# A change to a kernel

A Trainium2 kernel in Tile. Each change is traced through the code before it is run; then its result is given, and at the end why.

## The inputs

From the reference program:

~~~python
D_MODEL = 1024
BATCH = 1
SEQ = 512
DEPTH = 2
GRID_W = 64
CTX_LEN = 256
HEAD_DIM = 64
N_HEADS = D_MODEL // HEAD_DIM
HEADS_A = N_HEADS // 2
HEADS_B = N_HEADS - HEADS_A
GQA_GROUP = 4
KV_A = HEADS_A // GQA_GROUP
KV_B = HEADS_B // GQA_GROUP
WINDOW = 128
Q_BLOCK = 128
HEADS_C = D_MODEL // (2 * HEAD_DIM)
FFN_HIDDEN = ((8 * D_MODEL // 3 + 255) // 256) * 256
ROPE_THETA = 10000.0
EPS = 1e-6
NEG_INF = -1e30
N_EVEN = (DEPTH + 1) // 2
N_ODD = DEPTH // 2
EVEN_IN = (HEADS_A + 2 * KV_A + HEADS_B + 2 * KV_B) * HEAD_DIM
EVEN_OUT = (HEADS_A + HEADS_B) * HEAD_DIM
ODD_IN = 3 * 2 * HEADS_C * HEAD_DIM
ODD_OUT = HEADS_C * 2 * HEAD_DIM
kernel_name = "hybrid_dit_window_axial_diff_prefix"
_drawn_inputs = setup_inputs
def setup_inputs(seed: int = 0) -> dict:
    key = jax.random.key(seed)
    ks = jax.random.split(key, 26)
    f32 = jnp.float32
    def nrm(k, shape, s):
        return jax.random.normal(k, shape, f32) * s
    def gain(k, shape):
        return 1.0 + 0.02 * jax.random.normal(k, shape, f32)
    D, F, d = D_MODEL, FFN_HIDDEN, HEAD_DIM
    return {
        "x": nrm(ks[0], (BATCH, SEQ, D), 1.0),
        "c": nrm(ks[1], (BATCH, D), 1.0),
        "ctx": nrm(ks[2], (BATCH, CTX_LEN, D), 1.0),
        "c_ctx": nrm(ks[3], (D,), 1.0),
        "mod_w": nrm(ks[4], (DEPTH, D, 6 * D), 0.5 * D ** -0.5),
        "mod_b": nrm(ks[5], (DEPTH, 6 * D), 0.02),
        "norm_mix_w": gain(ks[6], (DEPTH, D)),
        "norm_ffn_w": gain(ks[7], (DEPTH, D)),
        "ev_w_in": nrm(ks[8], (N_EVEN, D, EVEN_IN), D ** -0.5),
        "ev_w_out": nrm(ks[9], (N_EVEN, EVEN_OUT, D), EVEN_OUT ** -0.5),
        "ev_qn_a": gain(ks[10], (N_EVEN, d)),
        "ev_kn_a": gain(ks[11], (N_EVEN, d)),
        "ev_qn_b": gain(ks[12], (N_EVEN, d)),
        "ev_kn_b": gain(ks[13], (N_EVEN, d)),
        "ev_sink_a": nrm(ks[14], (N_EVEN, HEADS_A), 0.5),
        "od_w_in": nrm(ks[15], (N_ODD, D, ODD_IN), D ** -0.5),
        "od_w_out": nrm(ks[16], (N_ODD, ODD_OUT, D), ODD_OUT ** -0.5),
        "od_qn": gain(ks[17], (N_ODD, d)),
        "od_kn": gain(ks[18], (N_ODD, d)),
        "od_lq1": nrm(ks[19], (N_ODD, d), 0.1),
        "od_lk1": nrm(ks[20], (N_ODD, d), 0.1),
        "od_lq2": nrm(ks[21], (N_ODD, d), 0.1),
        "od_lk2": nrm(ks[22], (N_ODD, d), 0.1),
        "od_subln": gain(ks[23], (N_ODD, 2 * d)),
        "ffn_w_in": nrm(ks[24], (DEPTH, D, 2 * F), D ** -0.5),
        "ffn_w_out": nrm(ks[25], (DEPTH, F, D), F ** -0.5),
    }
def setup_inputs(seed=0):
    import zlib
    import numpy as np
    out = dict(_drawn_inputs(seed))
    spreads = {}
    factors = {'norm_mix_w': 8.0,
     'norm_ffn_w': 6.625,
     'ev_qn_a': 8.0,
     'ev_kn_a': 8.0,
     'ev_qn_b': 8.0,
     'ev_kn_b': 8.0,
     'ev_sink_a': 8.0,
     'od_qn': 8.0,
     'od_kn': 8.0,
     'od_lq1': 8.0,
     'od_lk1': 8.0,
     'od_lq2': 37.516,
     'od_lk2': 8.0,
     'od_subln': 197.35}
    for name, (base, spread) in spreads.items():
        noise = np.random.default_rng([zlib.crc32(name.encode()), seed]).standard_normal(out[name].shape)
        drawn = base * np.exp(spread * noise) if base else spread * noise
        out[name] = __import__('jax').numpy.asarray(drawn.astype(out[name].dtype))
    for name, factor in factors.items():
        out[name] = (out[name] * factor).astype(out[name].dtype)
    return out
~~~

## The kernel

This version passes the check below. Parts that the changes do not touch are left out, as marked.

~~~python
import math
from contextlib import ExitStack
import numpy as np
import concourse.bass as bass
import concourse.tile as tile
from concourse import mybir
from concourse._compat import with_exitstack
F32 = mybir.dt.float32
F32R = mybir.dt.float32r
BF16 = mybir.dt.bfloat16
AF = mybir.ActivationFunctionType
ALU = mybir.AluOpType
AX = mybir.AxisListType
AP = bass.AP
P = 128
D = 1024
KT = D // P
SEQ = 512
CTX = 256
NT = (SEQ + CTX) // P
NTX = SEQ // P
TOK = SEQ + CTX
HD = 64
FFN = 2816
NF = FFN // P
EPS = 1e-6
NEG = -1e30
GRID_W = 64
THETA = 10000.0
CTX_FIRST = (4, 5, 0, 1, 2, 3)
# ... lines 31 to 37 stand in the diff
C_N = C_S4 + 4
def swap_pairs(ap):
    dims = [list(d) for d in ap.ap]
    step, n = dims[-1]
    return AP(ap.tensor, ap.offset + step, dims[:-1] + [[2 * step, n // 2], [-step, 2]])
# ... lines 43 to 48 left out
def backbone(es: ExitStack, tc: tile.TileContext, x, c, ctx, c_ctx, mod_w, mod_b, norm_mix_w, norm_ffn_w,
# ... lines 50 to 53 left out
    PSUM = bass.MemoryType.PSUM
    cp = es.enter_context(tc.tile_pool(name="cp", bufs=1))
    keep = es.enter_context(tc.tile_pool(name="keep", bufs=1))
    small = es.enter_context(tc.tile_pool(name="small", bufs=6))
    dram = es.enter_context(tc.tile_pool(name="dram", bufs=1, space=bass.MemoryType.DRAM))
    p_1 = es.enter_context(tc.tile_pool(name="p_1", bufs=1, space=PSUM))
    def score_banks():
        return tc.tile_pool(name="p_sc", bufs=2, space=PSUM, reuse_waits="tile")
    def block_banks():
        return tc.tile_pool(name="p_fb", bufs=2, space=PSUM, reuse_waits="tile")
    sc_pool = score_banks()
    p_sc = sc_pool.__enter__()
    turn = {"acc": 0, "tr": 0, "sum": 0}
    marks = {}
    def mark(ins):
        marks[ins.ins.engine] = ins.ins
        return ins
    def behind_marks():
        stack = ExitStack()
        for ins in marks.values():
            stack.enter_context(tc.issue_after(ins))
        return stack
    def phase_pool(name, side="left"):
        return tc.tile_pool(name=name, bufs=1, side=side, reuse_waits="tile")
    class Pool:
        def __init__(self, name, side="left"):
            self.cm = phase_pool(name, side)
            self.pool = self.cm.__enter__()
        def close(self):
            self.cm.__exit__(None, None, None)
    def raw_tile(shape, name):
        return keep.tile(shape, F32, name=name, tag="raw", bufs=2)
    def acc_tile(name, n=512, one=None):
        if one is None:
            one = turn["acc"] = 1 - turn["acc"]
        return p_1.tile([P, 512], F32, name=name, tag=f"acc{one}")[:, :n]
    def tr_tile(name, shape, dt=F32, one=None):
        if one is None:
            one = turn["tr"] = 1 - turn["tr"]
        return p_1.tile(shape, dt, name=name, tag=f"tr{one}")
# ... lines 94 to 98 left out
    rows = start.pool.tile([48, P], F32, name="rows")
    nc.scalar.dma_start(rows[0:8, :], c.rearrange("o (k p) -> (o k) p", p=P))
    nc.scalar.dma_start(rows[8:16, :], c_ctx.rearrange("(k p) -> k p", p=P))
    nc.scalar.dma_start(rows[16:32, :], norm_mix_w.rearrange("l (k p) -> (l k) p", p=P))
    nc.scalar.dma_start(rows[32:48, :], norm_ffn_w.rearrange("l (k p) -> (l k) p", p=P))
# ... lines 104 to 116 left out
    nc.scalar.activation(rows[0:16, :], rows[0:16, :], AF.Silu)
    pcol = tr_tile("pcol", [P, 48])
    nc.tensor.transpose(pcol, rows, ident[0:48, 0:48])
    cols = cp.tile([P, 48], F32, name="cols")
    nc.vector.tensor_copy(cols, pcol)
# ... lines 122 to 127 left out
    nc.vector.tensor_copy(s_pad[:, :, 0:2], cols[:, 0:16].rearrange("p (i k) -> p k i", i=2))
    sel2 = cst[:, C_S2:C_S2 + 2]
    def rsqrt(ss, n, inv, tag):
        r = small.tile([P, n], F32, name="rs_" + tag, tag="rs_" + tag)
        nc.gpsimd.tensor_scalar(r, ss, inv, EPS, ALU.mult, ALU.add)
        nc.gpsimd.tensor_tensor(r, r, neghalf[:, :n], ALU.pow)
# ... lines 134 to 144 stand in the diff
            w = new_tile([P, kp, width], "modw")
# ... lines 146 to 157 stand in the diff
        for b in range(nb):
            nc.tensor.transpose(pt[:, b, :], r[:, b * P:(b + 1) * P], ident)
        sums = small.tile([P, nb, 2], F32, name="modsum", tag="modsum", bufs=2)
        nc.vector.tensor_reduce(sums, pt.rearrange("p b (j c) -> p b c j", j=4)[:, :, 0:2, :], AX.X, ALU.add)
        add_mod(l, part, k0, k1, sums, 2)
    def mod_chunks_by_pool(chunks, pool):
        width = 256
        all_accs = []
        for l, part, n, streams in chunks:
            c0 = part * D + n * width
            accs = [pool.tile([P, width], F32, name="ma", tag="ma", bufs=4) for _ in range(streams)]
            for pc in range(2):
                w = pool.tile([P, 4, width], F32, name="modw", tag="mw", bufs=2)
                nc.sync.dma_start(
                    w, mod_w[l, pc * 4 * P:(pc + 1) * 4 * P, c0:c0 + width].rearrange("(j p) n -> p j n", p=P))
                for i, acc in reversed(list(enumerate(accs))):
                    pr = pool.tile([P, 4, width], F32, name="modp", tag="mp", bufs=1) if i else w
                    for k in range(4):
                        kk = 8 * i + 4 * pc + k
                        if i:
                            nc.gpsimd.tensor_scalar(pr[:, k], w[:, k], cols[:, kk:kk + 1], 1.0, ALU.mult, ALU.mult)
                        else:
                            nc.scalar.activation(pr[:, k], w[:, k], AF.Copy, scale=cols[:, kk:kk + 1])
                    nc.gpsimd.tensor_add(pr[:, 0:2], pr[:, 0:2], pr[:, 2:4])
                    if pc == 0:
                        nc.gpsimd.tensor_add(acc, pr[:, 0], pr[:, 1])
                    else:
# ... lines 185 to 190 stand in the diff
                             tile_position=(0, 32 * j))
# ... lines 192 to 197 stand in the diff
                             start=True, stop=True)
        i = 0
        for l, part, n, streams in chunks:
            add_mod(l, part, 2 * n, 2 * n + 2, ps[:, :, i:i + streams], streams)
            i += streams
    def add_mod(l, part, k0, k1, ps, streams):
        mc = modc[l][:, part, k0:k1, 0:streams]
        nc.vector.tensor_tensor(mc, ps, bc(bcol[:, l, part, k0:k1], 2, streams), ALU.add)
        if part in (1, 4):
            f = 0 if part == 1 else 1
            w0 = 16 + 16 * f + 8 * l
            nc.vector.scalar_tensor_tensor(aff[l][:, f, k0:k1, 0:streams], mc, 1.0,
                                           bc(cols[:, w0 + k0:w0 + k1], 2, streams), ALU.add, ALU.mult)
    def gate_row(l, part, i, pool, bank=None):
        ps = tr_tile("gps", [KT, P])
        nc.tensor.transpose(ps, modc[l][:, part, :, i], ident)
        row = small.tile([KT, P], F32, name="grow", tag="grow", bufs=2)
        nc.vector.tensor_copy(row, ps)
        mem = dram.tile([KT, P], F32, name="gmem", tag="gmem", bufs=2)
        nc.sync.dma_start(mem, row)
        g = pool.tile([P, D], F32, name=f"g{i}", tag=f"g{i}")
        nc.sync.dma_start(g, dram_rows(mem.rearrange("k p -> (k p)")))
        return g
    hT = [[keep.tile([P, KT, SEQ], F32R, name=f"hT{j}", tag=f"hT{j}"), None] for j in range(2)]
    def ctx_room(shape, dtype, name):
        return [keep.tile(shape, dtype, name=f"{name}{j}", tag=f"hTc{j}") for j in range(2)]
    def open_ctx():
        for j, new in enumerate(ctx_room([P, KT, TOK - SEQ], F32R, "hTc")):
            hT[j][1] = new
    open_ctx()
    def cols_T(j, s0, s1):
        return hT[j][0][:, :, s0:s1] if s1 <= SEQ else hT[j][1][:, :, s0 - SEQ:s1 - SEQ]
    def tile_T(j, t):
        return cols_T(j, t * P, (t + 1) * P)
    def norm_steps(t, xt, l, f, pool, tags=(("nh", 2), ("nhc", 2)), room=None):
        i = 0 if t < NTX else 1
        h, hc = room or (pool.tile([P, KT, P], F32, name=name, tag=tag, bufs=n)
# ... lines 235 to 238 left out
        r = rsqrt(ss, 1, 1.0 / D, "n")
        nc.gpsimd.tensor_scalar(h, xt, r, 1.0, ALU.mult, ALU.mult)
        yield
# ... lines 242 to 257 left out
        for _ in norm_steps(*args, **kw):
# ... lines 259 to 262 left out
        for c0 in range(0, n, m):
            c = (*[slice(None)] * (len(raw.shape) - 1), slice(c0, c0 + m))
            nc.gpsimd.tensor_sub(lo[c], raw[c], hi[c])
    def unit(pool, views, shape, bufs, name, sub=None, new_tile=raw_tile):
        raw = new_tile(shape, name + "r")
# ... lines 268 to 278 left out
    def load_x(t, back=False):
# ... lines 280 to 335 left out
    def rotate(raw, nq, nk, t, w, tb, pool):
# ... lines 337 to 344 left out
        parts = [p for p in ((0, 0, nq), (1, nq, nk)) if p[2]]
# ... lines 346 to 365 left out
    def residual(xt, ps, g, n, pool=None, eng=nc.vector, rb=2):
# ... lines 367 to 375 left out
    def weights0(b, wp, sub, new_tile=raw_tile):
        qc, kc, vc = ((b * 256, 512 + 64 * b, 640 + 64 * b) if b < 2 else
                      (768 + (b - 2) * 256, 1280 + 64 * (b - 2), 1408 + 64 * (b - 2)))
        ws = []
# ... lines 380 to 388 left out
    def in_proj0(b, ws, tabs, wp, st, qp):
# ... lines 390 to 393 left out
        late = None
        yield qs, kT, vv
        for t in CTX_FIRST:
# ... lines 397 to 412 left out
            def late(t=t, qd=qd, kd=kd):
# ... lines 414 to 426 left out
    def attend0(b, t, state, o_t, sink, negsink, mp):
# ... lines 428 to 447 left out
        for hp in range(2):
# ... lines 449 to 451 left out
            for hh in range(2):
                sc = p_sc.tile([P, 1024], F32, name="sc", tag="sc")
# ... lines 454 to 489 left out
        wide = mp.tile([P, 2, P], F32, name="wide", tag="wide")
# ... lines 491 to 520 left out
    def in_proj1(h, tabs, wp, st, wh, qp):
        wc, tb = tabs
        ws = []
# ... lines 524 to 533 left out
        late = None
        yield qs, kT, vv
        for t in CTX_FIRST:
# ... lines 537 to 557 left out
            def late(t=t, nq=nq, qd=qd if nq else None, kd=kd):
# ... lines 559 to 575 left out
    def attend1(h, t, state, o_t, nlam, subln, mp):
# ... lines 577 to 580 left out
        for a in range(2):
            sc = p_sc.tile([P, 1024], F32, name="sc", tag="sc")
# ... lines 583 to 618 left out
    def out_units(new_block, new_down, w_out):
        for k in range(KT):
            raw = raw_tile([P, D], "wor")
            nc.sync.dma_start(raw, w_out[0, k * P:(k + 1) * P, :])
            if k < KT // 2:
                u = []
                for c in range(2):
                    part = raw[:, c * 512:(c + 1) * 512]
# ... lines 627 to 636 left out
    class OutProj:
        def __init__(self, l, units, o_t, xs):
            self.l, self.units, self.ws, self.o_t, self.xs, self.g = l, units, [], o_t, xs, {}
        def gates(self, streams, pool, bank=None):
# ... lines 641 to 663 left out
        def some(self, ps, t, n, ks, first, last):
            ohi, olo = tile_T(0, t), tile_T(1, t)
            for k in ks:
                w = self.ws[k]
# ... lines 668 to 670 left out
                self.at = nc.tensor.matmul(ps, olo[:, k, :], a, start=False, stop=k == last)
        def begin(self, t, n, bank, ks=range(KT)):
            ps = acc_tile("ops", one=bank)
            self.some(ps, t, n, ks, ks[0], None)
            return ps
        def end(self, ps, t, n, ks, pool=None, add=nc.vector):
            self.some(ps, t, n, ks, None, ks[-1])
            residual(self.xs[t], ps, self.g[0 if t < NTX else 1], n, pool, add, 1)
        def sum(self, t, n, bank=None, pool=None, add=nc.vector, ks=range(KT)):
            ps = acc_tile("ops", one=bank)
            self.some(ps, t, n, ks, ks[0], ks[-1])
            residual(self.xs[t], ps, self.g[0 if t < NTX else 1], n, pool, add, 1)
        def sums(self, t, bank=None, pool=None, add=nc.vector, order=(range(KT), range(KT))):
            for n in range(2):
                self.sum(t, n, bank, pool, add, order[n])
        def last_sums(self, t):
            ohi, olo = tile_T(0, t), tile_T(1, t)
            ps = p_sc.tile([P, 1024], F32, name="ops", tag="sc")
            for k in range(KT):
                for x, j, q in ((ohi, 0, 0), (ohi, 1, 1), (olo, 0, 2)):
                    for n in range(2):
                        c = slice(n * 512, (n + 1) * 512)
                        nc.tensor.matmul(ps[:, c], x[:, k, :], self.ws[k][n][j],
                                         start=k == 0 and q == 0, stop=k == KT - 1 and q == 2)
            for n in range(2):
                residual(self.xs[t], ps[:, n * 512:(n + 1) * 512], self.g[0 if t < NTX else 1], n)
    chain = {}
    class Pinned:
        def __init__(self, eng):
            self.eng = eng
        def __getattr__(self, name):
            op = getattr(self.eng, name)
            def issue(*args, **kw):
                with tc.issue_after(chain[self.eng]) if self.eng in chain else ExitStack():
                    ins = op(*args, **kw)
                chain[self.eng] = ins.ins
                return ins
            return issue
    def ffn_by_blocks(l, xs, p_fb, new_blocks, new_down, fp, wr, rooms, done, ctx_part=None):
        half = KT // 2
        cols = SEQ // 2
        wf = ffn_w_in[l]
# ... lines 713 to 722 stand in the diff
            return raws
        def block():
            return [new_blocks(z) for z in "hl"]
        def halves(raw, a=nc.scalar, v=nc.vector):
            hi, lo = block()
# ... lines 728 to 730 left out
        def product(out, a, b, start=True, stop=True, eng=pe):
            for k in range(half):
                for x, y, q in ((a[0], b[0], 0), (a[0], b[1], 1), (a[1], b[0], 2)):
                    eng.matmul(out, x[:, k, :], y[:, k, :], start=start and k == 0 and q == 0,
                               stop=stop and k == half - 1 and q == 2)
        b11, b12, b21, b22 = ([hT[z][0][:, k * half:(k + 1) * half, c * cols:(c + 1) * cols] for z in range(2)]
                              for k in range(2) for c in range(2))
        rows = [[hT[z][0][:, k * half:(k + 1) * half, :SEQ] for z in range(2)] for k in range(2)]
        def places():
            return [p_fb.tile([P, SEQ], F32, name=n, tag=n) for n in ("pu", "pg")]
        def hidden(ps, a=nc.scalar, v=nc.vector, tiles=None, into=None):
            n = ps[0].shape[-1]
            sg = fp.tile([P, n], F32, name="sg", tag="sg", bufs=1)
            a.activation(sg, ps[1], AF.Silu)
            yield
            pu = ps[0]
            hi, lo = tiles or [fp.tile([P, n], F32R, name=f"hd{z}", tag=f"hd{z}", bufs=4) for z in "hl"]
            v.tensor_mul(pu, sg, pu)
            a.copy(hi, pu)
            yield
            v.tensor_sub(lo, pu, f32(hi))
            (hid if into is None else into).append((hi, lo))
        def first_pair():
            ws, ps = [], []
            for f in range(2):
                ws.append([[halves(r) for r in raw] for raw in load(f)])
                ps.append(places())
            for c, bs in enumerate(((b11, b21), (b12, b22))):
                for f in range(2):
                    for up in range(2):
                        for k in range(2):
                            product(ps[f][0 if up else 1][:, c * cols:(c + 1) * cols], ws[f][up][k], bs[k],
                                    k == 0, k == 1, nc.tensor)
            return ps
        def down(f, into=None):
            raw = raw_tile([P, D], "wdr")
            nc.sync.dma_start(raw, ffn_w_out[l, f * P:(f + 1) * P, :])
            yield
# ... lines 769 to 775 left out
        def group(t, n, keep):
# ... lines 777 to 780 left out
            acc = xs[t][:, n * 512:(n + 1) * 512]
# ... lines 782 to 792 left out
        def end(gen):
            for _ in gen:
                pass
# ... lines 796 to 799 left out
                f3, f4 = (wr.tile([P, half, cols], F32, name=f"tf{i}", tag="wr", bufs=4) for i in (2, 3))
# ... lines 801 to 817 left out
        todo, made = [], []
        class Weights:
            def __init__(self, f):
                (self.a11, self.a12), (self.a21, self.a22) = load(f)
                self.w = [None] * 7
            def combine(self, a, b, op):
                r = fp.tile([P, half, P], F32, name="ws", tag="ws", bufs=4)
# ... lines 825 to 835 left out
        def hi():
            if todo:
                w, i = todo.pop(0)
# ... lines 839 to 841 left out
                made.append((w.w[i], raw, i in (1, 2)))
        def lo():
            if made:
                (h, t), raw, by_pool = made.pop(0)
# ... lines 846 to 850 left out
        class Tile:
            def __init__(self, w, four=None):
                self.w = w.w
                self.ps = places()
                (self.e, self.b), (self.a, self.c) = ((p[:, :cols], p[:, cols:]) for p in self.ps)
                self.q, self.u, self.v, self.s = four or [fp.tile([P, cols], F32, name=n, tag=n, bufs=1) for n in "quvw"]
# ... lines 857 to 875 left out
                    dve.tensor_add(c, c, self.v)
                    self.rest = hidden(self.ps, act, dve)
                    next(self.rest)
        class Rest:
            def __init__(self, rest):
# ... lines 881 to 886 stand in the diff
            if last:
                next(last.rest)
            t.product(1)
            t.after(0)
            if last:
                end(last.rest)
# ... lines 893 to 900 left out
            end(groups[0])
# ... lines 902 to 912 left out
            end(groups[1])
            end(dn)
            after.sums1()
            if early:
                after.sums2()
            next(groups[2])
            t.after(4)
            lo()
            hi()
            t.product(5)
            end(groups[2])
# ... lines 924 to 937 stand in the diff
            order = ((0, 0), (0, 1), (1, 0), (0, 2), (0, 3), (1, 1), (0, 4), (1, 2), (0, 5), (0, 6),
                     (1, 3), (1, 4), (1, 5), (1, 6))
            for n, (second, i) in enumerate(order):
                if second and not b:
                    four = wr.tile([P, 4, cols], F32, name="quvw", tag="wr", bufs=4)
                    b = Tile(wb, [four[:, k] for k in range(4)])
                (b if second else a).product(i)
                if n == 0:
                    next(last.rest)
# ... lines 947 to 950 left out
                if n == 1:
                    end(last.rest)
                lo()
                hi()
                if n == 4:
                    wb.sums4()
                if n in (1, 2):
# ... lines 958 to 976 stand in the diff
                    end(a.rest)
            b.after(6)
            next(b.rest)
            end(b.rest)
            for r in res:
                end(r)
        hid, wd = [], []
        pending = [(t, n) for t in range(NTX) for n in range(2)]
        def plain(ws):
            ps = places()
            for up in range(2):
                for k in range(2):
# ... lines 989 to 996 stand in the diff
                self.w.append(block())
                a.copy(self.w[-1][0], self.raws[len(self.w) - 1])
            def lo(self):
                hi, lo = self.w[-1]
                dve.tensor_sub(lo, self.raws[len(self.w) - 1], f32(hi))
        def ctx_group(t, n, keep):
            turn["sum"] = (turn["sum"] + 1) % 4
            ps = p_1.tile([P, 512], F32, name="dps", tag=("acc0", "tr0", "acc1", "tr1")[turn["sum"]])
            for j in range(2):
                down_part(ps, chid[j], cwd[j], t, n, j == 0, j == 1)
            acc = cacc[t][:, n * 512:(n + 1) * 512]
            if keep:
                nc.scalar.copy(acc, ps)
            yield
            if not keep:
# ... lines 1012 to 1021 stand in the diff
            last = None
            four = [(t, n) for t in range(2) for n in range(2)]
            for f in range(NF):
                nxt = Plain((f + 1) % NF)
                d = down(f, cwd)
                next(d)
                two = [ctx_group(*tn, f < 4) for tn in four[f % 2 * 2:f % 2 * 2 + 2]] if f > 1 else []
                ps = [p[:, :width] for p in places()]
                for i in range(2):
                    product(ps[0], cur.w[i], ct[i], i == 0, i == 1)
                nxt.hi()
                if last:
                    next(last)
                nxt.lo()
                if last:
                    end(last)
# ... lines 1038 to 1041 left out
                for i in range(2):
                    product(ps[1], cur.w[2 + i], ct[i], i == 0, i == 1)
                for g in two[:1]:
                    end(g)
# ... lines 1046 to 1050 left out
                last = hidden(ps, nc.scalar, dve, None, chid)
                next(last)
                next(d)
                nxt.hi()
                nxt.lo()
                end(d)
                for g in two[1:]:
# ... lines 1058 to 1065 stand in the diff
            downs = [down(0), down(1)]
            for d in downs:
                next(d)
            ps = places()
            for i in range(2):
                product(ps[0], cur.w[i], rows[i], i == 0, i == 1)
            nxt.hi(act)
            next(last)
            nxt.lo()
            end(last)
# ... lines 1076 to 1080 left out
            for d in downs:
                end(d)
            tt.terms()
            for i in range(2):
                product(ps[1], cur.w[2 + i], rows[i], i == 0, i == 1)
            for _ in range(2):
# ... lines 1087 to 1090 left out
            for g in two:
                end(g)
            for t in range(2):
                pool.tensor_mul(cacc[t], cacc[t], g1)
                pool.tensor_add(cacc[t], cacc[t], xs[NTX + t])
            fp = ctx_part.end(cacc)
# ... lines 1097 to 1099 left out
            end(rest)
            xs = [keep.tile([P, D], F32, name=f"acc{t}", tag="xo", bufs=6) for t in range(NTX)]
            w = Weights(2)
            todo.extend((w, i) for i in range(7))
            cur = nxt
            ps = places()
            for i in range(2):
                product(ps[0], cur.w[i], rows[i], i == 0, i == 1)
# ... lines 1108 to 1111 left out
            for _ in range(4):
# ... lines 1113 to 1120 left out
            last = Rest(hidden(ps, act, dve))
# ... lines 1122 to 1127 left out
        else:
            first = first_pair()
            w2 = [[halves(r, act, dve) for r in raw] for raw in load(2)]
            end(hidden(first[0], act, dve, first_hid))
            for t in range(NTX):
                nc.sync.dma_start(out[0, t * P:(t + 1) * P, :], xs[t])
# ... lines 1134 to 1136 left out
            w3 = [[halves(r, act, dve) for r in raw] for raw in load(3)]
            end(hidden(first[1], act, dve))
            for d in downs:
                end(d)
            ps2 = plain(w2)
            tt.terms()
            for t, n in pending[:4]:
                end(group(t, n, True))
            w4 = Weights(4)
            w5 = Weights(5)
            todo.extend((w4, i) for i in range(7))
            end(hidden(ps2, act, dve))
# ... lines 1149 to 1158 left out
            for d in downs:
                end(d)
            rest = hidden(ps3, act, dve)
            next(rest)
            end(group(*pending[4], True))
            tt.split_last()
            end(group(*pending[5], True))
# ... lines 1166 to 1168 left out
            end(group(*pending[6], True))
            end(rest)
            hi()
            lo()
            end(group(*pending[7], True))
            w5.sums1()
            w5.sums2()
            del hid[:2], wd[:2]
# ... lines 1177 to 1189 stand in the diff
            if f < NF - 3:
                todo.extend((nxt, i) for i in range(7))
# ... lines 1192 to 1197 stand in the diff
            last = by_blocks(w, nxt, after, d, some, last, f == NF - 3)
# ... lines 1199 to 1205 stand in the diff
        last_two(w, nxt, dns, last)
        for part in range(2):
            four = pending[part * 4:part * 4 + 4]
            open_ = [p_1.tile([P, 512], F32, name="dps", tag=f"acc{i}") for i in range(2)]
            open_.extend(places())
            if part == 0:
# ... lines 1212 to 1214 left out
            for ps, (t, n) in zip(open_, four):
                for j in range(3 * (part == 0), 4):
                    down_part(ps, hid[j], wd[j], t, n, j == 0, j == 3)
                residual(xs[t], ps, g, n)
                done(xs, t, n)
    def block_rooms(pool, n):
        return lambda z: pool.tile([P, KT // 2, P], F32R, name="wb" + z, tag="wb" + z, bufs=n)
    def down_rooms(pool):
        return lambda z: pool.tile([P, D], F32R, name="wd" + z, tag="wd" + z, bufs=4)
    class Pairs:
        def __init__(self):
            self.new = self.last = None
        def push(self, gen):
            self.flush()
            self.new, self.last = gen, self.new
            next(gen)
            if self.last:
                next(self.last)
        def step(self):
            next(self.new)
            self.flush()
        def flush(self):
            for _ in self.last or ():
                pass
            self.last = None
        def end(self):
            self.flush()
            for _ in self.new:
                pass
    class Staggered:
        def __init__(self):
            self.last = ()
        def push(self, gen):
            next(gen)
            self.flush()
            self.last = gen
# ... lines 1251 to 1255 left out
        return start.pool.tile(shape, F32, name=name, tag="mw", bufs=6)
    def start_mod(n):
        for part in range(2):
            mod_chunk(0, part, n, raw_tile if n == 3 and part == 0 else start_tile, start.pool, f"acc{part}", p_sc)
    wp = Pool("mw0", "right")
    xs = {t: load_x(t) for t in CTX_FIRST[:2]}
# ... lines 1262 to 1268 left out
        nc.scalar.activation(h, xs[t], AF.Square, accum_out=ss)
# ... lines 1270 to 1287 left out
    ws = weights0(0, wp.pool, None, start_tile)
# ... lines 1289 to 1292 left out
    at = Pool("mix0")
# ... lines 1294 to 1301 left out
    for _ in proj:
# ... lines 1303 to 1305 left out
    for b in range(4):
# ... lines 1307 to 1309 left out
        if b < 3:
            if b == 1:
                tables0(1, tabs, wp.pool)
            ws = weights0(b + 1, wp.pool, nc.gpsimd.tensor_sub)
            proj = in_proj0(b + 1, ws, tabs, wq.pool, (even if b % 2 else odd).pool, (wq if b % 2 else odd).pool)
            nxt = next(proj)
        if b == 3:
# ... lines 1317 to 1324 left out
            xs = [None] * NT
            oproj = OutProj(0, out_units(new_block, new_down, ev_w_out), o_t, xs)
            oproj.gates(2, opa.pool, 0)
        for i, t in enumerate(order):
            for hp in range(2):
                if hp == 1:
                    att.step()
                elif t != order[0]:
                    att.push(attend0(b, t, state, o_t, sink, negsink, at.pool))
# ... lines 1334 to 1337 left out
                if b == 3 and hp == 0 and i == 2:
                    room = [z[:, 0] for z in ctx_room([P, 1, KT, P], F32, "nroom")]
# ... lines 1340 to 1344 left out
                if b == 3 and 2 <= i <= 3:
                    if hp == 0:
                        norm = norm_steps(order[i - 2], xs[order[i - 2]], 0, 1, None, room=room)
                        next(norm)
                    else:
                        for _ in norm:
                            pass
# ... lines 1352 to 1354 left out
            for _ in range(MODS0[b] if i % 2 or not proj else 0):
                if mods:
                    mod_chunk(*mods.pop(0), raw_tile, at.pool, "acc0")
        state = nxt
    att.end()
# ... lines 1360 to 1364 left out
    at.close()
    op = Pool("op0")
    for t in range(NTX, NT):
        norm_hT(t, xs[t], 0, 1, op.pool)
    op.close()
    sc_pool.__exit__(None, None, None)
    fb_pool = block_banks()
# ... lines 1372 to 1396 stand in the diff
            fp.close()
# ... lines 1398 to 1403 stand in the diff
            for j, m in enumerate(self.cx):
                xt = wr.pool.tile([P, D], F32, name="cxb", tag="wr", bufs=4)
                nc.sync.dma_start(xt, m)
                norm_hT(NTX + j, xt, 1, 0, wr.pool, (("wr", 4), ("wr", 4)))
    def done0(acc, t, n):
        if n == 0:
            return
        nc.sync.dma_start(out[0, t * P:(t + 1) * P, :], acc[t])
        norm_hT(t, acc[t], 1, 0, wr.pool, (("wr", 4), ("wr", 4)))
    fp = Pool("ffn0c")
    rooms = []
    def new_room0(j):
        if j < 2:
            if not rooms:
                rooms.extend(ctx_room([P, 2, KT // 2, SEQ // 2], F32R, "tc"))
            return rooms[j][:, 0], rooms[j][:, 1]
        return [keep.tile([P, KT // 2, SEQ // 2], F32R, name=f"t3{z}", tag="xo", bufs=6) for z in "hl"]
    ffn_by_blocks(0, xs, fb_pool.__enter__(), new_block, new_down, fp.pool, wr.pool,
# ... lines 1422 to 1431 left out
    o_t = [keep.tile([P, D], F32, name=f"o{t}", tag="xo", bufs=6) for t in range(NTX)]
    tabs = head_tables(tab.pool, od_qn[0], od_kn[0], 2, 2)
    wp = Pool("mw1", "right")
    fp.close()
    wr.close()
    woe = Pool("woe")
    at = Pool("mix1")
    subln = at.pool.tile([P, P], F32, name="subln")
    nc.sync.dma_start(subln, dram_rows(od_subln[0]))
    nc.vector.tensor_scalar(subln, subln, 1.0 - LAM_INIT, None, ALU.mult)
    nlam = neg_lambda(at.pool)
    states = [Pool(f"state{i}") for i in range(3)]
    state = [None] * 8
    def stream():
        for h in range(8):
            proj = in_proj1(h, tabs, wp.pool, states[(7 - h) % 3].pool, wh, at.pool)
            state[h] = next(proj)
            yield from proj
# ... lines 1450 to 1457 left out
    xs = [None] * NTX
    early = []
    def in_ctx_room(shape):
        if not early:
            early.extend(ctx_room([P, 2, D], F32R, "woc"))
        both = early.pop(0)
# ... lines 1464 to 1466 left out
        return woe.pool if k < 2 else in_ctx_room if k < 4 else w1[0].pool
    def units1():
        subs = (by_pieces, by_pieces, by_pieces, by_pieces, None, nc.gpsimd.tensor_sub, None, nc.gpsimd.tensor_sub)
        for k in range(KT):
            def views(raw, k=k):
# ... lines 1472 to 1477 stand in the diff
        for t in range(NTX):
            att.push(attend1(h, t, state[h], o_t, nlam, subln, at.pool))
            if h == 6 and 1 <= t <= 2:
                oproj.weights(2, False)
            if h == 6 and t == 3:
                oproj.operand(0, 0, 7)
                ps = oproj.begin(0, 0, 0, range(4))
                with tc.issue_after(oproj.at.ins):
                    next(tiles)
            if h == 7 and t == 0:
# ... lines 1488 to 1493 left out
                w1.append(Pool("w1u", "right"))
# ... lines 1495 to 1499 left out
            if h == 7 and t == 1:
                oproj.operand(0, 7, KT)
                oproj.operand(1, 0, 7)
                with tc.high_priority(-1000):
                    oproj.end(ps, 0, 0, [7], opa.pool, nc.gpsimd)
            if h == 7 and t == 2:
                oproj.operand(1, 7, KT)
# ... lines 1507 to 1514 stand in the diff
    oproj.operand(3)
    norm1(0)
    oproj.sums(1, 0, opa.pool, nc.gpsimd)
    norm1(1)
    oproj.sums(2, 0, opa.pool, nc.gpsimd)
# ... lines 1520 to 1524 left out
    at.close()
    woe.close()
    w1.pop().close()
    blocks = Pool("w1b", "right")
    downs = Pool("w1d", "right")
    fp = Pool("ffn1")
    sc_pool.__exit__(None, None, None)
    fb_pool = block_banks()
    def new_room(j):
        if j < 2:
            if not rooms:
                rooms.extend(ctx_room([P, 2, KT // 2, SEQ // 2], F32R, "tc"))
            return rooms[j][:, 0], rooms[j][:, 1]
        return [keep.tile([P, KT // 2, SEQ // 2], F32R, name=f"t3{z}", tag="xo", bufs=6) for z in "hl"]
    rooms = []
    ffn_by_blocks(1, xs, fb_pool.__enter__(), block_rooms(blocks.pool, 9), down_rooms(downs.pool), fp.pool, fp.pool,
                  [lambda j=j: new_room(j) for j in range(3)],
                  lambda acc, t, n: nc.sync.dma_start(out[0, t * P:(t + 1) * P, n * 512:(n + 1) * 512],
                                                      acc[t][:, n * 512:(n + 1) * 512]))
    fb_pool.__exit__(None, None, None)
    fp.close()
    downs.close()
    blocks.close()
def _constants():
# ... lines 1549 to 1555 left out
    t = np.arange(SEQ)
# ... lines 1557 to 1575 left out
def kernel(**inputs):
# ... lines 1577 to 1582 left out
    arrays, args = {}, []
    for name in _INS:
        a = np.ascontiguousarray(inputs[name])
        arrays[f"in_{name}_dram"] = a
        args.append(nc.dram_tensor(f"in_{name}_dram", a.shape, _mybir.dt.from_np(a.dtype), kind="ExternalInput").ap())
    for i, (shape, dtype) in enumerate(_OUTS):
        dt = _mybir.dt.from_np(np.dtype(dtype))
        args.append(nc.dram_tensor(f"out_{i}_dram", shape, dt, kind="ExternalOutput").ap())
# ... lines 1591 to 1595 left out
~~~

## The check

Each version is built for the chip and then run in the instruction-level simulator with its race detector on. The run must end, and the outputs must be finite and agree with the reference within bounds. A version can fail by a data race, a semaphore race, a deadlock, NaN or inf, wrong values, a read of memory that it has not written, or a refusal by the build. The simulator fills memory that was never written with NaN and refuses most reads of bytes that still belong to an earlier tile. Tile gives a tile its slot at its first write; tiles of one tag take their slots in the order in which the code first writes them, while other ready work may be reordered; a deadlock over slots is found when the kernel is built.

## Change 1, to the kernel above

~~~diff
--- before.py
+++ after.py
@@ -31,7 +31,7 @@
 WBUF = 6
 PBUF = 4
 MODS0 = (0, 2, 2, 0)
-MODS1 = (0, 1, 1, 1, 1, 1, 1, 1, 2, 3, 0)
+MODS1 = (1, 1, 1, 1, 1, 1, 1, 1, 2, 2, 0)
 LAST_ORDER = (0, 1, 2, 4, 5, 3)
 LAM_INIT = 0.8 - 0.6 * math.exp(-0.3)
 C_ID, C_S2, C_ONE, C_S4 = 0, 128, 130, 258
@@ -134,11 +134,12 @@
         return r
     modc = [cp.tile([P, 6, KT, 2], F32, name=f"modc{l}") for l in range(2)]
     aff = [cp.tile([P, 2, KT, 2], F32, name=f"aff{l}") for l in range(2)]
-    def mod_chunk(l, part, n, new_tile, pool, bank, wide=None, room=("modr", 1)):
+    def mod_chunk(*args, **kw):
+        for _ in mod_steps(*args, **kw):
+            pass
+    def mod_steps(l, part, n, new_tile, pool, bank, wide=None, room=("modr", 1)):
         width, pieces = 256, 2
         c0 = part * D + n * width
-        ps = p_1.tile([P, width], F32, name="mod", tag=bank) if wide is None else \
-            wide.tile([P, 1024], F32, name="mod", tag="sc")[:, :width]
         kp = KT // pieces
         ws = []
         for pc in range(pieces):
@@ -146,12 +147,16 @@
             nc.sync.dma_start(
                 w, mod_w[l, pc * kp * P:(pc + 1) * kp * P, c0:c0 + width].rearrange("(j p) n -> p j n", p=P))
             ws.append(w)
+        yield
+        ps = p_1.tile([P, width], F32, name="mod", tag=bank) if wide is None else \
+            wide.tile([P, 1024], F32, name="mod", tag="sc")[:, :width]
         for i, k in enumerate([*range(kp, KT), *range(kp)]):
             j = i % 4
             nc.tensor.matmul(ps[32 * j:32 * j + 32, :], s_pad[:, k, :], ws[k // kp][:, k % kp, :],
                              start=i < 4, stop=i >= 4, tile_position=(0, 32 * j))
         r = pool.tile([P, width], F32, name="modr", tag=room[0], bufs=room[1])
         nc.scalar.copy(r, ps)
+        yield
         nb = width // P
         k0, k1 = n * nb, (n + 1) * nb
         pt = p_1.tile([P, nb, P], F32, name="modcol", tag=bank)
@@ -185,6 +190,43 @@
                         nc.gpsimd.tensor_add(pr[:, 0], pr[:, 0], pr[:, 1])
                         nc.gpsimd.tensor_add(acc, acc, pr[:, 0])
             all_accs.extend(accs)
+        yield
+        yield from mod_rows(chunks, all_accs)
+    def mods_by_vector(chunk, pool):
+        l, part, n, _ = chunk
+        width = 256
+        c0 = part * D + n * width
+        acc = pool.tile([P, width], F32, name="ma", tag="ma", bufs=2)
+        def load(pc):
+            w = raw_tile([P, 4, width], "modw")
+            nc.sync.dma_start(
+                w, mod_w[l, pc * 4 * P:(pc + 1) * 4 * P, c0:c0 + width].rearrange("(j p) n -> p j n", p=P))
+            return w
+        def add(w, pc):
+            for k in range(4):
+                s = cols[:, 4 * pc + k:4 * pc + k + 1]
+                if pc or k:
+                    nc.vector.scalar_tensor_tensor(acc, w[:, k], s, acc, ALU.mult, ALU.add)
+                else:
+                    nc.vector.tensor_scalar(acc, w[:, k], s, 1.0, ALU.mult, ALU.mult)
+        w = load(0)
+        yield
+        with behind(nc.vector):
+            add(w, 0)
+        w = load(1)
+        yield
+        with behind(nc.vector):
+            add(w, 1)
+        yield
+        with behind(nc.tensor):
+            for _ in mod_rows([chunk], [acc]):
+                pass
+        yield
+    def behind(eng):
+        last = next((i for i in reversed(nc.cur_bb.bb.instructions) if i.engine == eng.engine), None)
+        return tc.issue_after(last) if last is not None else ExitStack()
+    def mod_rows(chunks, all_accs):
+        width = 256
         ps = tr_tile("modrow", [P, width])
         for j, acc in enumerate(all_accs):
             nc.tensor.matmul(ps[32 * j:32 * j + 32, :], cst[:, C_ONE:C_ONE + 32], acc, start=True, stop=True,
@@ -192,6 +234,7 @@
         m = len(all_accs)
         r = all_accs[0]
         nc.scalar.copy(r[:32 * m], ps[:32 * m])
+        yield
         ps = tr_tile("modcol", [P, 2, m])
         for b in range(2):
             nc.tensor.matmul(ps[:, b, :], r[:32 * m, b * P:(b + 1) * P], cst[:32 * m, C_S4:C_S4 + m],
@@ -713,10 +756,10 @@
         pe, dve, act, pool = (Pinned(e) for e in (nc.tensor, nc.vector, nc.scalar, nc.gpsimd))
         sub, add = ALU.subtract, ALU.add
         first_hid = None if ctx_part else [fp.tile([P, SEQ], F32R, name=f"hd{z}", tag=f"hd{z}", bufs=4) for z in "hl"]
-        def load(f):
+        def load(f, room=None):
             raws = []
             for up in range(2):
-                raw = wr.tile([P, KT, P], F32, name="wr", tag="wr", bufs=4)
+                raw = room([P, KT, P], "wr") if room else wr.tile([P, KT, P], F32, name="wr", tag="wr", bufs=4)
                 c0 = up * FFN + f * P
                 nc.sync.dma_start(raw, wf[:, c0:c0 + P].rearrange("(j p) n -> p j n", p=P))
                 raws.append((raw[:, :half], raw[:, half:]))
@@ -881,6 +924,7 @@
                 self.rest = rest
         def by_blocks(w, nxt, after, dn, groups, last, early):
             t = Tile(w)
+            back = resumed(0, dve, raw_tile) if early else None
             t.product(0)
             nxt.sums3()
             hi()
@@ -924,14 +968,21 @@
             lo()
             if not early:
                 after.sums2()
+            if early:
+                next(back)
+                next(back)
             t.product(6)
             t.after(5)
             hi()
             lo()
             next(groups[3])
             t.after(6)
+            if early:
+                end(back)
             end(groups[3])
             return t
+        def wr_room(shape, name):
+            return wr.tile(shape, F32, name=name, tag="wr", bufs=4)
         def last_two(wa, wb, dns, last):
             a, b = Tile(wa), None
             res = []
@@ -958,19 +1009,20 @@
                     next(dns[0])
                 if n == 3:
                     end(dns[0])
-                    res.append(resumed(0))
-                if n == 8 and ctx_part:
-                    ctx_part.back()
+                    res.append(resumed(1, pool, wr_room))
                 if n in (4, 5):
                     next(dns[1])
                 if n == 6:
                     end(res.pop())
+                    res.append(resumed(2, pool, wr_room))
                 if n == 7:
                     end(dns[1])
-                    res.extend((resumed(1), resumed(2)))
+                if n == 9:
+                    end(res.pop())
                 if n == 10:
-                    end(res.pop(0))
-                    res.append(resumed(3))
+                    res.append(resumed(3, dve, wr_room))
+                if n == 10 and ctx_part:
+                    ctx_part.back()
                 if n == 11:
                     next(a.rest)
                 if n == 12:
@@ -989,8 +1041,8 @@
                     product(ps[0 if up else 1], ws[up][k], rows[k], k == 0, k == 1)
             return ps
         class Plain:
-            def __init__(self, f):
-                gate, up = load(f)
+            def __init__(self, f, room=None):
+                gate, up = load(f, room)
                 self.raws = [*up, *gate]
                 self.w = []
             def hi(self, a=nc.scalar):
@@ -1012,10 +1064,15 @@
                 dve.tensor_add(acc, acc, ps)
         if ctx_part:
             width = TOK - SEQ
+            ctx_part.begin(fp)
+            for n, tag in ((4, "hd"), (1, "sg")):
+                for z in "hl"[:n]:
+                    fp.tile([P, TOK - SEQ], F32R if n > 1 else F32, name=tag, tag=tag + z if n > 1 else tag, bufs=n)
+            fp.tile([P, D], F32, name="g1", tag="g1")
             cacc = [fp.tile([P, D], F32, name="cacc", tag="cacc", bufs=2) for _ in range(2)]
             ct = [[hT[z][1][:, k * half:(k + 1) * half, :] for z in range(2)] for k in range(2)]
             chid, cwd = [], []
-            cur = Plain(0)
+            cur = Plain(0, raw_tile)
             for _ in range(4):
                 cur.hi()
                 cur.lo()
@@ -1058,8 +1115,7 @@
                     end(g)
                 if f % 2 and f > 1:
                     del chid[:2], cwd[:2]
-                if f % 2 == 0:
-                    ctx_part.middle(f // 2, fp)
+                ctx_part.middle(f, fp)
                 cur = nxt
             g1 = gate_row(l, 5, 1, fp)
             nxt = Plain(1)
@@ -1177,13 +1233,14 @@
             w, nxt = w4, w5
             last = None
             first = 4
-        def resumed(t):
-            xr = raw_tile([P, D], "xr")
+        def resumed(t, eng, room):
+            xr = room([P, D], "xr")
             nc.sync.dma_start(xr, out[0, t * P:(t + 1) * P, :])
             def rest():
                 yield
-                pool.tensor_mul(xs[t], xs[t], g)
-                pool.tensor_add(xs[t], xs[t], xr)
+                eng.tensor_mul(xs[t], xs[t], g)
+                yield
+                eng.tensor_add(xs[t], xs[t], xr)
             return rest()
         for f in range(first, NF - 2):
             after = Weights(f + 2)
@@ -1192,6 +1249,8 @@
             else:
                 todo.extend(((nxt, 0), (nxt, 1), (after, 0), (nxt, 2), (nxt, 3), (after, 1), (nxt, 4), (after, 2),
                              (nxt, 5), (nxt, 6), (after, 3), (after, 4), (after, 5), (after, 6)))
+            if f == NF - 4:
+                g = gate_row(l, 5, 0, fp)
             d = down(f)
             next(d)
             some = [group(*tn, f < 4) for tn in pending[f % 2 * 4:f % 2 * 4 + 4]]
@@ -1199,7 +1258,6 @@
             w, nxt = nxt, after
             if f % 2:
                 del hid[:2], wd[:2]
-        g = gate_row(l, 5, 0, fp)
         dns = [down(NF - 2), down(NF - 1)]
         for d in dns:
             next(d)
@@ -1372,25 +1430,44 @@
     wr = Pool("wr0")
     parts = [(1, part, n, 2 if part < 2 else 1) for part in range(3) for n in range(4)]
     class CtxPart:
-        def middle(self, p, pool):
-            if p == 0:
-                with tc.issue_after(chain[nc.tensor]):
+        def begin(self, pool):
+            self.late = []
+            self.rows = [(0, 5, n) for n in range(4)]
+            for tag, n, shape in (("mw", 2, [P, 4, 256]), ("mp", 1, [P, 4, 256]), ("ma", 4, [P, 256])):
+                pool.tile(shape, F32, name=tag, tag=tag, bufs=n)
+        def middle(self, f, pool):
+            todo, self.late = self.late, []
+            for k, steps in todo:
+                if k > f:
+                    self.late.append((k, steps))
+                    continue
+                with behind(nc.tensor):
+                    if next(steps, self) is not self:
+                        self.late.append((f + 1, steps))
+            if f == 0:
+                with behind(nc.tensor):
                     for t in LAST_ORDER[2:]:
                         if t < NTX:
                             norm_hT(t, xs[t], 0, 1, pool, (("mw", 2), ("mp", 1)))
-                for n in range(4):
-                    mod_chunk(0, 5, n, lambda shape, name: pool.tile(shape, F32, name=name, tag="mw", bufs=2), pool,
-                              f"tr{n % 2}", room=("ma", 4))
-                return
-            if p == 2:
+            if f == 4:
                 for t in range(NTX):
                     nc.sync.dma_start(out[0, t * P:(t + 1) * P, :], xs[t])
-            n = MODS1[p]
-            if n:
-                mod_chunks_by_pool(parts[:n], pool)
+            if f % 2 == 0 and MODS1[f // 2]:
+                n = MODS1[f // 2]
+                steps = mod_chunks_by_pool(parts[:n], pool)
                 del parts[:n]
+                next(steps)
+                self.late.append((f + 3, steps))
+            if f % 4 == 3 and self.rows:
+                steps = mod_steps(*self.rows.pop(0), raw_tile, pool, "tr0", room=("ma", 4))
+                next(steps)
+                self.late.append((f + 1, steps))
         def end(self, acc):
             nonlocal fp
+            for _, steps in self.late:
+                with behind(nc.tensor):
+                    for _ in steps:
+                        pass
             self.cx = [dram.tile([P, D], F32, name=f"cx{j}", tag=f"cx{j}") for j in range(2)]
             for m, t in zip(self.cx, acc):
                 nc.sync.dma_start(m, t)
@@ -1398,6 +1475,10 @@
             fp = Pool("ffn0")
             for z in "hl":
                 fp.pool.tile([P, SEQ], F32R, name=f"hd{z}", tag=f"hd{z}", bufs=4)
+            fp.pool.tile([P, KT // 2, P], F32, name="ws", tag="ws", bufs=4)
+            fp.pool.tile([P, SEQ], F32, name="sg", tag="sg", bufs=1)
+            for z in "quvw":
+                fp.pool.tile([P, SEQ // 2], F32, name=z, tag=z, bufs=1)
             return fp.pool
         def back(self):
             open_ctx()
@@ -1472,6 +1553,7 @@
                 yield raw, od_w_out[0, k * P:(k + 1) * P, :]
             yield unit(out_pool(k), views, [P, D], 2 if k < 2 else 4, "wo", subs[k])
     oproj = OutProj(1, units1(), o_t, xs)
+    moving = []
     def norm1(t):
         norm_hT(t, xs[t], 1, 1, opa.pool, tags=(("nh", 2), ("nhc", 2)))
     for h in range(8):
@@ -1507,8 +1589,12 @@
                 oproj.operand(2, 0, 7)
                 with tc.high_priority(-1000):
                     oproj.sum(0, 1, 0, opa.pool, nc.gpsimd)
-            if 1 <= h <= 4 and t < 3:
-                mod_chunk(1, 3 + (3 * h + t - 3) // 4, (3 * h + t - 3) % 4, raw_tile, at.pool, "acc0")
+            step = h * NTX + t
+            for m in moving:
+                next(m, None)
+            if step % 2 == 0 and step < 24:
+                moving.append(mods_by_vector((1, 3 + step // 8, step // 2 % 4, 1), at.pool))
+                next(moving[-1])
             emit((h + 1) * NT + 2 + (2, 3, 5, 6)[t])
     att.flush()
     oproj.operand(2, 7, KT)
~~~

### Trace

**1. The hunks.**
- MODS1 is redistributed.
- `mod_chunk` drains a new generator, `mod_steps`. Its PSUM tile (tag `bank`) is now made after the loads.
- `mod_chunks_by_pool` becomes a generator whose tail is `mod_rows` (tags `tr0`/`tr1`).
- `mods_by_vector` is new (tags `raw`, `ma`), and `behind` adds order edges.
- `load`/`Plain` take an optional room, and `Plain(0, raw_tile)` uses tag `raw`.
- `by_blocks` resumes tile 0. `last_two` resumes 1, 2 and 3 in tag `wr`, and `ctx_part.back()` moves from n=8 to n=10.
- `resumed` gets an engine and a room. `g = gate_row(...)` moves to `f == NF - 4`.
- Reservations are added in the ctx pool and in `ffn0`.
- `CtxPart.middle` runs at every f and carries unfinished generators in `late`. `end` drains them.
- Layer 1's `mod_chunk` calls become `moving` generators.

**2. Are all modulation chunks still computed?** `parts` holds 12. New MODS1: eight ones, then 2, 2, 0, giving 12 at f=0..18. The first eight have two streams (`m`=2); the last four come two at a time with one stream (`m`=2).

`self.rows` has four entries, taken at f=3, 7, 11, 15 and finished by f=17. `g1 = gate_row(l, 5, 1, fp)` follows the loop, so part 5 is written first.

The group from f=18 runs its first rows at f=21 and is put back as (22). No f=22 exists, but `end` runs `for _ in steps`, before `fp.close()`. Nothing is lost.

**3. Are the generator stages consumed in step?** `mod_steps` has two yields: loads at creation, matmuls and `r` at f+1, transposes and `add_mod` at f+2. There `next(steps, self)` returns `self` and it is dropped.

`mod_chunks_by_pool` yields after the Pool work; at f+3 it enters `mod_rows` up to the yield, and at f+4 it ends. These match.

**4. Can tag `ma` (4 slots) lock up?** f=0 writes two and f=2 two more.

At f=4, `middle` first finishes the f=0 generator, freeing two. The row chunk's `r` takes one and the new Pool group wants two, so its second waits for another slot. `r` is released at f=5 by transposes that need only the scalar copy, not the stalled Pool work. The f=5 rows of the f=2 group need Pool work already queued ahead.

f=8, 12 and 16 repeat this count; f=18 has the f=16 group's two and two free after the f=14 group ends. It always drains.

**5. Can tag `raw` (2 slots) lock up in the ctx loop?** At the end of f=3, `mod_steps` loads two pieces into both slots. `down(4)` then starts `raw_tile([P, D], "wdr")` and must wait for the chunk's matmuls, traced only at the end of f=4 and placed behind the last TensorE instruction.

Does any f=4 TensorE work need `down(4)`? At f=4, `ctx_group` uses `chid[j], cwd[j]` for j=0,1, the pair (2,3). The f=4 products use `cur.w`, loaded through `wr`. Their PSUM tags cycle `acc0,tr0,acc1,tr1`, so the second group's bank was read two trips earlier.

The chunk's own `tr0` follows the f=0 group's `modcol`, which follows the first f=4 group, whose add comes before `next(d)` splits the weights. Even if the hidden split of `down` is pinned on `dve`, only later `dve` work queues behind it. TensorE passes, the matmuls free the slots, and `down(4)` proceeds.

`Plain(0, raw_tile)` takes both slots, but its four `hi`/`lo` follow at once.

**6. Is xs[0] complete when `by_blocks` multiplies it early?** `early` is f=NF-3=19. Even trips handle `pending[0:4]` (t 0,1), odd trips t 2,3. Tile 0's last group is in f=18 and ends inside that call with `end(groups[3])`. At f=19 only t 2,3 are summed.

What remains, pairs 18 to 21, goes through `residual(xs[t], ps, g, n)`, which already applies `g`. So the order is right. xs[2] and xs[3] are resumed in `last_two`, after f=19.

`g` is assigned at f=18, before its first use at f=19. Its `modc` part 5 is older still.

**7. Does `resumed` run every operation?** In `by_blocks`, two `next(back)` reach the yield after the multiply, and `end(back)` adds. In `last_two`, tile 1 is appended at n=3 and popped at n=6, tile 2 at n=6 and n=9, tile 3 at n=10, ended after the loop. Each `res.pop()` finds one entry. `xr` for tile 0 shares `raw` with `down(19)`, one slot each, and both are freed before `dns` load.

**8. Tag `wr` (4 slots) in `last_two`.** At n=3: two for `wb`, one for `four`, one for `xr`, provided `wa` is released. The fourteen interleaved todo items put `wa`'s last ones near n=2 or 3 if about seven were converted in `by_blocks`; some hi/lo lines are left out, so that count is approximate. A delay there would wait on earlier-traced work.

At n=10, `four` and tile 3's `xr` stay, leaving two for `back`'s `xt` and norm tiles. If `back` needs three, it waits for `xr`, whose add is on `dve` and needs nothing from `back`. `back` uses unpinned `nc.` engines, so other ready work can go first.

`open_ctx` reuses `hTc`, which holds the term rooms; its writes wait for their last product. No cycle appears.

**9. Layer 1's vector chunks.** Steps 0, 2, ..., 22 give parts 3 to 5 and n 0 to 3: twelve. Stages run at s, s+1, s+2, s+3; the last rows come at step 25 (h=6, t=1), before h=7's gates and the norms after the loop.

Only stream 0 is produced where both were before. Layer 1 keeps `xs = [None] * NTX`, and `norm_steps` picks `i = 0 if t < NTX`, so stream 1 is not read by printed lines.

The arithmetic uses `cols[:, 0:8]`, silu of c. The first term is a `tensor_scalar` that writes `acc`, so no unwritten read occurs. The operands are SBUF, all from partition 0, which also meets the Trainium skill's Vector page on two inputs sharing a start quadrant.

**10. `raw` and `behind(nc.vector)` in layer 1.** One mod tile is held from s to s+1 while `emit` traces other raw tiles. Its release is placed behind the last vector instruction. A cycle needs that instruction to depend on a raw tile waiting for this slot; the other slot keeps circulating, since one mod tile at most is outstanding: `add(w, 0)` comes before `load(1)`, and `add(w, 1)` before the next chunk's load. The weight splits are left out; no printed line needs two raw tiles held together there.

`ma` with two slots: a chunk releases at s+3 and the next writes at s+3 in order. `mod_rows` toggles `turn["tr"]` twice, so parity is kept. Space grows by 1 KiB in `at`; the total cannot be formed.

**11. The reservations.** The `hd` tiles are F32R [P,256] with four buffers, `sg` [P,256] and `g1` [P,1024]; in `ffn0`, `ws`, `sg` and `quvw` have the sizes used later. Never written, they take no slot.

**12. Weighing.** No printed line gives a wrong value or an unwritten read. The residual risk is a slot deadlock through unseen splits, then SBUF space. The riskiest new access is the early `eng.tensor_mul(xs[t], xs[t], g)`, closed by f=18's `end(groups[3])`. The forecast is that the version should pass.

Verdict before the run: it passes the check (chance of passing: 73 in 100).

### Result

The version passed the check. It also gave the right result on a Trainium2 chip.

## Why change 1 passed

A near version produced NaN or inf:

~~~text
NonfiniteError: gps_16704 has 512 nan elements, 50%
~~~

From that version to this one:

~~~diff
--- before.py
+++ after.py
@@ -1465,4 +1465,8 @@
         def end(self, acc):
             nonlocal fp
+            for _, steps in self.late:
+                with behind(nc.tensor):
+                    for _ in steps:
+                        pass
             self.cx = [dram.tile([P, D], F32, name=f"cx{j}", tag=f"cx{j}") for j in range(2)]
             for m, t in zip(self.cx, acc):
~~~

The easiest place to break is the last Pool group. `MODS1[9]` is 2, so at f=18 `mod_chunks_by_pool` takes the last two `parts`: layer 1, part 2, n=2 and n=3. It is stored with f+3=21. At f=21 `next(steps, self)` stops at the yield in `mod_rows` after `nc.scalar.copy`, and the generator goes back with 22. `NF` is 22, so no f=22 comes. Only the added loop in `end`, `for _ in steps:`, runs the column matmuls and `add_mod`, before `fp.close()`.

Without that loop, `modc[1][:, 2, 4:8, 0]` is never written: `add_mod` gets `2 * n, 2 * n + 2`, which is 4 to 8 for these chunks. `gate_row` transposes `modc[l][:, part, :, i]` into a `gps` tile of 8 by 128, or 1024 elements. Four missing rows are 512, exactly the "512 nan elements, 50%" of the message. The message gives only the tile name; that it is layer 1's part 2 gate is likely, since the `gates` body is left out, but no other printed chunk remains unfinished.

The deciding rule comes from the code: a generator carried in `late` does its remaining work only when advanced. The NaN fill is the check's; no run of the near version on a chip is shown.

The trace in hindsight. The forecast was right. Step 2 decided it: it followed the f=18 group to (22), noted that no f=22 exists, and closed it with `for _ in steps`; the near version fails exactly when that loop is missing. Step 12 nevertheless named the early `eng.tensor_mul(xs[t], xs[t], g)` as the riskiest access. One detail is false: step 6 says that tile 0's last group ends with `end(groups[3])`, and step 12 repeats it. At f=18 `groups` is (0,0), (0,1), (1,0), (1,1), so tile 0's last group ends at `end(groups[1])` and `groups[3]` belongs to tile 1; the conclusion that xs[0] is complete before f=19 still holds. Steps 5, 8 and 10 rested partly on left-out lines: the weight splits and the todo conversion count. The successful build settles the open doubts about a slot deadlock and SBUF space for this version.

To carry over. When a change splits work into generators advanced once per loop trip, count the advances the last-started one still needs against the trips left, and find the line that drains the rest before its result is read.
